# A change to a kernel

A Trainium2 kernel in raw Bass. Each change is traced through the code before it is run; then its result is given, and at the end why.

## The inputs

From the reference program:

~~~python
D_MODEL = 1024
BATCH = 1
SEQ = 256
DEPTH = 2
DEC_BATCH = 8
DEC_SEQ = 1
PAST_LEN = 256
PAGE_SIZE = 128
S5_WIDTH = D_MODEL // 4
S5_GROUP = 16
S5_GROUPS = S5_WIDTH // S5_GROUP
S5_STATE = 64
SB_HEADS = 4
SB_HEAD_DIM = 64
SB_WIDTH = SB_HEADS * SB_HEAD_DIM
SB_BLOCK = 128
SB_BIAS_INIT = -7.0
RET_WIDTH = D_MODEL - S5_WIDTH - SB_WIDTH
RET_HEADS = 4
RET_DV = RET_WIDTH // RET_HEADS
RET_DK = RET_DV // 2
RET_QK = RET_HEADS * RET_DK
RET_CHUNK = 128
ROPE_BASE = 10000.0
D_FF = 2816
CONV_W = 3
LN_EPS = 1e-5
RMS_EPS = 1e-6
ALPHA = (2.0 * DEPTH) ** 0.25
BETA = (8.0 * DEPTH) ** -0.25
SPLITS = [S5_WIDTH, SB_WIDTH, SB_WIDTH, SB_WIDTH, RET_QK, RET_QK, RET_WIDTH, RET_WIDTH]
D_IN = sum(SPLITS)
kernel_name = "hybrid_s5_stickbreak_retention_convffn_step"
F32 = jnp.float32
~~~

The reference program's inputs, by name, type and shape:

~~~text
x_prompt: float32 [1, 256, 1024]
x_sample: float32 [8, 1, 1024]
cache_k: float32 [2, 20, 128, 4, 64]
cache_v: float32 [2, 20, 128, 4, 64]
state_s5_re: float32 [2, 8, 16, 64]
state_s5_im: float32 [2, 8, 16, 64]
state_ret: float32 [2, 8, 4, 64, 128]
state_conv: float32 [2, 8, 2, 5632]
page_table: int32 [8, 2]
ln_in_g: float32 [1024]
ln_in_b: float32 [1024]
w_in: float32 [2, 1024, 2560]
s5_lambda_re: float32 [2, 16, 64]
s5_lambda_im: float32 [2, 16, 64]
s5_log_step: float32 [2, 16]
s5_b_re: float32 [2, 16, 64, 16]
s5_b_im: float32 [2, 16, 64, 16]
s5_c_re: float32 [2, 16, 16, 64]
s5_c_im: float32 [2, 16, 16, 64]
s5_d: float32 [2, 256]
s5_w_glu: float32 [2, 256, 256]
norm_a_g: float32 [2, 256]
norm_b_g: float32 [2, 256]
sb_logit_bias: float32 [2, 4]
ret_gn_g: float32 [2, 512]
ret_gn_b: float32 [2, 512]
w_out: float32 [2, 1024, 1024]
ln1_g: float32 [2, 1024]
ln1_b: float32 [2, 1024]
ffn_w_up: float32 [2, 1024, 5632]
ffn_conv_w: float32 [2, 3, 5632]
ffn_conv_b: float32 [2, 5632]
ffn_w_down: float32 [2, 2816, 1024]
ln2_g: float32 [2, 1024]
ln2_b: float32 [2, 1024]
~~~

## The kernel

This version passes the check below. Parts that the changes do not touch are left out, as marked.

~~~python
import math
from contextlib import ExitStack
import numpy as np
import concourse.bass as bass
from concourse import mybir
F32 = mybir.dt.float32
F32R = mybir.dt.float32r
ALU = mybir.AluOpType
ACT = mybir.ActivationFunctionType
P = 128
SEQ, NS = 256, 8
T = SEQ + NS
DEPTH, D_MODEL, D_FF = 2, 1024, 2816
KT = D_MODEL // P
FT = D_FF // P
HEADS, DH, DV = 4, 64, 128
# ... lines 17 to 19 left out
J = 8
HJ = J // 2
DEC = 384
U, QB_, KB, VB_, QC, KC, VC, GC = 0, 2, 4, 6, 8, 10, 12, 16
N_IN, N_OUT, N_UP = 20, KT, 2 * FT
N_DOWN = KT * FT // 8
UNITS = N_IN + N_OUT + N_UP + N_DOWN
RING = 5
RAW, RAW_UP = 3, 2
RAWS = [RAW, RAW_UP, RAW, RAW_UP]
GB = T + 2
UP = N_IN + N_OUT
SPLIT = [i for i in range(N_IN, UNITS) if not UP <= i < UP + RAW_UP]
SPLITS = len(SPLIT)
# ... lines 34 to 49 stand in the diff
for _n, _w in PER.items():
    COL[_n] = _at
    _at += _w
PER_LAYER = _at - 2 * KT
# ... lines 54 to 63 left out
def hybrid_step(nc, A, O):
    with ExitStack() as ctx:
        sems = {}
        def S(name):
            if name not in sems:
                sems[name] = ctx.enter_context(nc.semaphore(name))
            return sems[name]
# ... lines 71 to 80 left out
        hb = at("hb", [P, N_IN, T])
        work = at("work", [P, 6, HJ, T])
        hff_hi = at("hff_hi", [P, FT, T], over=("hb", 0), dt=F32R)
        hff_lo = at("hff_lo", [P, FT, T], over=("hb", FT * T), dt=F32R)
        kv = at("kv", [P, NS, PAGES, 256])
        ZT = at("ZT", [P, 2, 1600])
        Z, SPL = ZT[:, 0], ZT[:, 1]
        here[0] += 4 * (SRING * 8 * P - 3200)
        SR = at("SR", [P, NS, 2, DV])
        VBC = at("VBC", [P, NS, DV])
# ... lines 91 to 100 left out
        x_hi = at("x_hi", [P, KT, T], over=("SR", 0), dt=F32R)
        x_lo = at("x_lo", [P, KT, T], over=("SR", KT * T), dt=F32R)
# ... lines 103 to 133 left out
        lnr = at("lnr", [P, T])
# ... lines 135 to 144 left out
        qsd = at("qsd", [P, 2, NS, HEADS])
        qkd = at("qkd", [P, 2, NS, HEADS])
        prev = at("prev", [P, N_UP, 2, NS])
        spre = at("spre", [P, N_UP, NS])
        cout = at("cout", [P, N_UP, 10])
# ... lines 150 to 156 left out
        gcol = at("gcol", [P, RAW, 2])
        rnd = at("rnd", [P, 1])
        pidx = at("pidx", [1, NS * PAGES], dt=mybir.dt.int32)
        assert here[0] <= nc.sbuf_usable_end, (here[0], nc.sbuf_usable_end)
        C = {n: cst[:, i] for i, n in enumerate(CONSTS)}
        ps = ctx.enter_context(nc.psum_tensor("ps", [P, 8, 512], F32))
        def pv(L, name, i=0, n=1):
            c = L * PER_LAYER + COL[name] + i
            return vec[:, c:c + n]
        PER_LN = {"lnc": 1, "lnd": KT, "lnsq": KT, "lnmean": 1, "lnvar": 1, "lnmu2": 1,
                  "lnv": 1, "lnln": 1, "lnr": 1, "xn": KT, "zg": KT, "nmr": 1}
        def needq(eng, name, q, k):
            eng.wait_ge(S(name), q * PER_LN[name] + k)
        def needr(eng, name, q, k):
            eng.wait_ge(S(name), sum(RAWS[:q]) + k)
        class Engine:
            def __init__(self, eng, own):
                self.eng, self.own, self.n, self.last = eng, own, {}, None
            def did(self, ins, name=None):
                name = name or self.own
                ins.then_inc(S(name), 1)
                self.n[name] = self.n.get(name, 0) + 1
                self.last = (name, self.n[name])
            def settle(self):
                if self.last:
                    self.eng.wait_ge(S(self.last[0]), self.last[1])
        def need(eng, name, L, k):
# ... lines 184 to 190 stand in the diff
                "qk": 1, "trk": 1, "kd": 1, "trv": 2, "vt": 2, "trvb": 1, "vbt": 1,
                "vb": 2, "vbev": 2, "rin": 4, "ri": 4, "rstate": 1, "rso": 1, "srg": 1, "sr": 1, "qs": 5,
                "rsq": 1, "otev": 1, "rot": 1, "osamp": 1, "ro": 4, "oev": 4, "gmean": 4, "gd": 4, "gsq": 4,
                "gvar": 4, "gv1": 1, "gr": 1, "gsil": 2,
                "catc": 4, "qz0": 1, "qb": 2, "sbz": 4, "zev": 4, "sbzs": 1, "zrow": 1, "zst": 1, "zs": 1,
                "spe": 1, "spl": 1, "sbs": 4, "zsub": 4, "sbss": 1, "zsubs": 1, "zmin": 1, "wexp": 1, "w": 1,
# ... lines 197 to 203 stand in the diff
        def wait_low(eng, L, i):
            mine = [u for u in SPLIT if by_pool(u) == by_pool(i)]
            eng.wait_ge(S("w_lo_pool" if by_pool(i) else "w_lo_dve"), L * len(mine) + mine.index(i) + 1)
        def split_slot(i):
            return SPLIT.index(i) % SRING
# ... lines 209 to 215 left out
        def _(sp):
# ... lines 217 to 231 left out
            def unit(L, i):
                n = L * UNITS + i
                if n >= RING:
# ... lines 235 to 237 left out
                    else:
                        sp.wait_ge(S("used"), former + 1)
                sp.dma_start(ring[:, ring_slot(n)], A["units"][n]).then_inc(S(f"ld_w{ring_slot(n)}"), 16)
            def pages(L, what, part=0, parts=1):
                n = NS * PAGES // parts
# ... lines 243 to 246 left out
            for L in range(DEPTH):
# ... lines 248 to 261 left out
                else:
                    sp.wait_ge(S("used"), UNITS * L)
# ... lines 264 to 271 left out
                sp.dma_start(prev[:], A["prev"][L]).then_inc(S("ld_prev"), 16)
# ... lines 273 to 284 left out
        def _(pe):
# ... lines 286 to 288 left out
            def claim(bank, reader, L, k):
                if bank in holder:
                    h = holder[bank]
                    (needr if h[0] == "rawh" else needq if h[0] in PER_LN else need)(pe, *h)
                holder[bank] = (reader, L, k)
                return ps[:, bank]
# ... lines 295 to 304 left out
            def split_product(out, i, b, hi, lo, start, stop):
                wh, wl = w_hi[:, split_slot(i), b], w_lo[:, split_slot(i), b]
                mm(out, wh, hi, start=start, stop=False)
                mm(out, wh, lo, start=False, stop=False)
                return mm(out, wl, hi, start=False, stop=stop)
# ... lines 310 to 363 left out
            def s5_b(L, hf, c):
# ... lines 365 to 367 left out
                for jj in range(HJ):
                    bank = claim(4 + jj, "buev", L, 2 * hf + c + 1)
# ... lines 370 to 372 left out
            def s5_c(L, hf):
# ... lines 374 to 376 left out
                bank = claim(2, "yd", L, hf + 1)
                for c, X in enumerate((P1, P3)):
                    for jj in range(HJ):
                        ins = mm(bank[32 * jj:32 * jj + 32, 0:T], s5c[:, c, hf * HJ + jj], X[:, jj],
                                 start=(c == 0), stop=(c == 1), tile_position=(0, 32 * jj))
                E.did(ins, "s5y")
            def s5_glu(L):
                need(pe, "gelu", L, 1)
                pe.wait_ge(S("ld_wglu"), 16 * (L + 1))
                for m in range(2):
                    bank = claim(2 + m, "sig", L, 1)
# ... lines 388 to 391 left out
            def rms(L, sq, wait, reader, name, b):
                need(pe, wait, L, 1)
                bank = claim(b, reader, L, 1)
# ... lines 395 to 397 left out
            def transposes(L):
                need(pe, "in_evac", L, VC + 4 - RAW)
                for tt in range(2):
                    bank = claim(4 + tt, "vt", L, tt + 1)
                    for h in range(HEADS):
                        ins = nc.tensor.transpose(bank[:, h * P:(h + 1) * P],
                                                  hb[:, VC + h, tt * P:(tt + 1) * P], C["ident"])
# ... lines 405 to 411 stand in the diff
                            ins = mm(bank[32 * h:32 * h + 32, b * DV:(b + 1) * DV], v, C["ident"], start=True, stop=True,
                                     tile_position=(0, 32 * h))
                    E.did(ins, "vb")
            def k_transposes(L):
                need(pe, "qk", L, 1)
                bank = claim(2, "kd", L, 1)
                for tt in range(2):
                    for half in range(2):
                        ins = nc.tensor.transpose(bank[:, tt * 256 + half * P:tt * 256 + (half + 1) * P],
                                                  hb[:, KC + half, tt * P:(tt + 1) * P], C["ident"])
# ... lines 422 to 427 left out
            def ret_inner(L):
                need(pe, "qk", L, 1)
                banks = [claim(4 + h, "ri", L, h + 1) for h in range(HEADS)]
                for k0, q0, o0, o1 in ((0, 0, 0, SEQ), (P, P, SEQ, DEC)):
                    for half in range(2):
                        for h in range(HEADS):
                            r = slice(32 * h, 32 * h + 32)
                            ins = mm(banks[h][:, o0:o1], hb[r, KC + half, k0:k0 + P], hb[r, QC + half, q0:SEQ],
                                     start=(half == 0), stop=(half == 1))
                            if k0 and half:
                                E.did(ins, "rin")
            def ret_state(L):
                need(pe, "kd", L, 1)
                need(pe, "vt", L, 2)
                bank = claim(3, "rso", L, 1)
# ... lines 443 to 448 left out
            def ret_samples(L):
                need(pe, "srg", L, 1)
                need(pe, "qs", L, 5)
                bank = claim(2, "osamp", L, 1)
                for half in range(2):
                    mm(bank[:, 256:288], C["ones"], qkd[:, half].rearrange("p b h -> p (b h)"),
                       start=(half == 0), stop=(half == 1))
# ... lines 456 to 501 left out
            def sb_sample_scores(L):
                need(pe, "qb", L, 2)
                pe.wait_ge(S("ld_kv"), 16 * NS * PAGES * (2 * L + 1))
# ... lines 505 to 532 left out
            def sb_values(L):
                need(pe, "w", L, 1)
                need(pe, "vbt", L, 1)
                for ht in range(2):
                    bank = claim(6 + ht, "ybev", L, ht + 1)
                    for h in (2 * ht, 2 * ht + 1):
                        r = 64 * (h % 2)
                        o = bank[r:r + 64]
                        w0, w1 = Z[:, h * DEC:h * DEC + SEQ], Z[:, h * DEC + SEQ:(h + 1) * DEC]
# ... lines 542 to 546 left out
            def sb_sample_values(L):
                need(pe, "w", L, 1)
                pe.wait_ge(S("ld_kv"), 16 * NS * PAGES * (2 * L + 2))
# ... lines 550 to 558 left out
            def sb_values_turn(L):
                need(pe, "ysev", L, 1)
                bank = claim(3, "ybs", L, 1)
# ... lines 562 to 569 left out
            for L in range(DEPTH):
                at_ = AT[L]
                raw_first(2 * L)
                for i in range(1, RAW):
# ... lines 574 to 576 left out
                for i in range(RAW, N_IN):
                    out = claim(in_bank(i), "in_evac", L, i - RAW + 1)[:, 0:T]
                    tile8(L, i, out, lambda k: x[:, k],
                          (lambda k: need(pe, "x", L, k + 1)) if i == RAW else None)
# ... lines 581 to 596 left out
                        sb_tails(L)
                    if i == at_["c1"]:
                        s5_c(L, 1)
                    if i == at_["glu"]:
# ... lines 601 to 606 stand in the diff
                        k_transposes(L)
                    if i == at_["values"]:
                        sb_values(L)
                    if i == at_["sv"]:
# ... lines 611 to 613 left out
                    if i == at_["rt"]:
                        ret_samples_turn(L)
                    if i == at_["yt"]:
                        sb_values_turn(L)
                    if L > 0 and i == at_["vt"]:
# ... lines 619 to 625 stand in the diff
                    if i == at_["rms"]:
                        rms(L, sqa, "sqa", "rmsl", "rms", 2)
                        rms(L, sq2, "sqb", "rmsl", "rms", 3)
                    if i == at_["gvar"]:
                        gn_vars(L)
                ret_state(L)
                outs = [claim(OUT_AT[i], "z", L, i + 1)[:, 0:T] for i in range(3)]
                for k in range(KT):
                    for i in range(3):
                        if k == 0:
                            wait_low(pe, L, N_IN + i)
                        need(pe, "cat_lo_dve" if k > 3 else "cat_lo_pool", L, k % 4 + 1)
                        ins = split_product(outs[i], N_IN + i, k, cat_hi[:, k], cat_lo[:, k], k == 0, k == KT - 1)
                        if k == KT - 1:
                            E.did(ins, "used")
                for i in range(3, N_OUT):
                    out = claim(OUT_AT[i % 4], "z", L, i + 1)[:, 0:T]
                    wait_low(pe, L, N_IN + i)
                    for k in range(KT):
                        ins = split_product(out, N_IN + i, k, cat_hi[:, k], cat_lo[:, k], k == 0, k == KT - 1)
                    E.did(ins, "used")
                    if i == 3:
                        need(pe, "z", L, 1)
                        ln_shift(2 * L + 1)
# ... lines 650 to 661 stand in the diff
                    out = claim(m % 4, "z", L, 8 + m + 1)[:, 0:T]
                    for k in range(FT):
                        blk = m * FT + k
                        u = UP + N_UP + blk // 8
# ... lines 666 to 669 left out
                        ins = split_product(out, u, blk % 8, hff_hi[:, k], hff_lo[:, k], k == 0, k == FT - 1)
                        if blk % 8 == 7:
                            E.did(ins, "used")
# ... lines 673 to 678 left out
        def tile_done(eng, L, i):
            eng.wait_ge(S("used"), L * UNITS + i + 1)
        def down_done(eng, L, m):
            last = (m + 1) * FT - 1
            if last % 8 == 7:
                eng.wait_ge(S("used"), L * UNITS + UP + N_UP + last // 8 + 1)
            else:
                ends = [q for q in range(KT) if ((q + 1) * FT) % 8 != 0]
                eng.wait_ge(S("down"), L * len(ends) + ends.index(m) + 1)
        def branch_done(L, k):
            return [("cata", L, k + 1), ("catb", L, k - 1), ("catc", L, k - 3)][min(k // 2, 2)]
        def bcast(ap, shape, axis):
            return ap.unsqueeze(axis).to_broadcast(shape)
        @block.scalar
        def _(act):
            E = Engine(act, "act_step")
            f = nc.scalar.activation
            def split_hi(L, i):
                n = L * UNITS + i
                act.wait_ge(S(f"ld_w{ring_slot(n)}"), 16 * (n // RING + 1))
                if SPLIT.index(i) < SRING:
                    need(act, "sbys", L, 1)
                else:
                    former = SPLIT[SPLIT.index(i) - SRING]
                    act.wait_ge(S("used"), L * UNITS + former + 1)
                E.did(nc.scalar.copy(w_hi[:, split_slot(i)], ring[:, ring_slot(n)]), "w_hi")
# ... lines 705 to 725 left out
            def ln_scaled(q, gb, between):
# ... lines 727 to 729 left out
                for t in range(KT):
                    needq(act, "lnd", q, t + 1)
                    E.did(f(zg[:, t, 0:T], z[:, t], ACT.Identity, scale=gb[:, t:t + 1]), "zg")
# ... lines 733 to 735 left out
            def ln_in(L):
                q = 2 * L
                correction = corrections(q)
                if L == 0:
                    act.wait_ge(S("ld_vec0"), 16)
                    gb = vec[:, 0:2 * KT]
                else:
                    logs()
                    needq(act, "xn", q - 1, KT)
                    tile_done(act, L - 1, UP + N_UP - 1)
                    gb = pv(L - 1, "ln2_g", 0, 2 * KT)
# ... lines 747 to 750 left out
                ln_scaled(q, gb, between)
                correction(0)
                for t in range(KT):
                    needq(act, "xn", q, t + 1)
                    E.did(f(x[:, t], z[:, t], ACT.Identity, scale=gb[:, t:t + 1], bias=gb[:, KT + t:KT + t + 1]), "x")
                    if t == 3:
                        correction(1)
                if AT[L]["b00"] < RAW:
# ... lines 759 to 763 left out
            def ln_up(L):
                q = 2 * L + 1
                correction = corrections(q)
                gb = pv(L, "ln1_g", 0, 2 * KT)
                logs()
                needq(act, "xn", q - 1, KT)
                act.wait_ge(S("st_kv"), 16 * (L + 1))
                def between(t):
                    if t == 2:
                        split_hi(L, N_IN + 7)
                    if t in (4, 5):
# ... lines 775 to 791 stand in the diff
                if jj == 0:
                    act.wait_ge(S("turned"), L + 1)
                    need(act, "bb", L, 1)
                q, p = tabs[1]
                j = HJ + jj
                hi, lo = fhi[:, j:j + 1], flo[:, j:j + 1]
                f(p[:, jj], steps[:], ACT.Identity, scale=hi)
                f(q[:, jj], steps[:], ACT.Identity, scale=hi, bias=rnd[:])
                E.did(f(low[:, jj], steps[:], ACT.Identity, scale=lo), "turns1")
            def ln_end():
                q = 2 * DEPTH
                logs()
                needq(act, "xn", q - 1, KT)
                for t in range(KT):
                    needq(act, "lnd", q, t + 1)
                    square(q, t)
                rate(q)
                g, b = pv(DEPTH - 1, "ln2_g", 0, 8), pv(DEPTH - 1, "ln2_b", 0, 8)
                for t in range(KT):
                    needq(act, "xn", q, t + 1)
                    E.did(f(x[:, t], z[:, t], ACT.Identity, scale=g[:, t:t + 1], bias=b[:, t:t + 1]), "x")
            def s5_params(L, part):
# ... lines 814 to 820 left out
                if part == 2:
                    act.wait_ge(S("s5par_v"), 3 * L + 3)
                    f(disc[:, 5], disc[:, 4], ACT.Sin)
                    E.did(f(disc[:, 6], disc[:, 7], ACT.Sin, bias=halfpi[:], scale=-1.0), "s5par_a")
            def s5_tables(L, hf):
# ... lines 826 to 830 left out
                E.did(f(TS, TS, ACT.Sin, scale=TWO_PI_IN), "tab")
                E.did(f(TC, TC, ACT.Sin, bias=halfpi[:], scale=-TWO_PI_IN), "tab")
# ... lines 833 to 835 left out
            def s5_evac(L, hf, c):
# ... lines 837 to 839 left out
                E.did(nc.scalar.copy((BR, BI)[c], ps[:, 4:8, 0:T]), "buev")
            def sb_first(L):
                for h in range(HEADS):
                    need(act, "sbz", L, h + 1)
                    E.did(f(Z[:, h * DEC:(h + 1) * DEC], ps[:, 4 + h, 0:DEC], ACT.Identity, scale=DH ** -0.5,
                            bias=pv(L, "bias", h)), "zev")
                E.settle()
                E.did(f(SPL[:], Z[:], ACT.Abs))
            def sb_logs(L):
                logs()
                E.settle()
                E.did(f(SPL[:], SPL[:], ACT.Exp, scale=-1.0))
                E.settle()
                E.did(f(SPL[:], SPL[:], ACT.Ln, bias=1.0), "spe")
            def v_tokens(L):
                for tt in range(2):
                    need(act, "trv", L, tt + 1)
                    E.did(nc.scalar.copy(VT[:, tt], ps[:, 4 + tt]), "vt")
# ... lines 858 to 864 stand in the diff
                E.did(nc.scalar.copy(cat_hi[:, k], cat[k]), "cat_hi")
            def gate(L, p):
                need(act, "up_free", L, 2 * p + 2)
                c = conv[:, (2 * p + 1) % CSLOTS]
                E.did(f(c, c, ACT.Silu), "fs")
            def hidden_hi(L, p):
# ... lines 871 to 873 left out
                E.did(nc.scalar.copy(hff_hi[:, p], conv[:, (2 * p + 1) % CSLOTS]), "hff_hi")
# ... lines 875 to 881 left out
            for L in range(DEPTH):
                at_ = AT[L]
                ln_in(L)
                for i in range(RAW, N_IN):
                    tile_done(act, L, i)
                    if L > 0 and i == RAW:
                        act.wait_ge(S("st_kv"), 16 * L)
                    E.did(nc.scalar.copy(hb[:, i], ps[:, in_bank(i), 0:T]), "in_evac")
                    if i == 3:
                        E.settle()
                        needr(act, "rawh", 2 * L, RAW)
                        need(act, "qz0", L, 1)
                        for c in range(2):
                            r = slice(64 * c, 64 * c + 64)
                            E.did(nc.scalar.copy(qz[r, :, c:c + 103:34].rearrange("p g (b h) -> p g b h", b=2),
# ... lines 897 to 904 left out
                    if L == 0:
                        for jj in range(HJ):
                            if i == TURNS_AT[0][jj]:
                                s5_turns_up(L, jj)
                    if i == at_["ss"]:
# ... lines 910 to 912 left out
                        E.did(f(zsb[:], ps[:, 2, 0:2 * P], ACT.Identity, scale=DH ** -0.5, bias=pv(L, "biasr")), "zrow")
                    if i == at_["sc"]:
                        need(act, "zst", L, 1)
                        E.did(nc.scalar.copy(Z[:, 4 * DEC:4 * DEC + 64].rearrange("p (k r) -> p k r", r=8),
                                             sample_rows(3, 2 * P)[:, :, 0:8]), "zs")
                        sb_first(L)
                    if i == at_["vbt"]:
                        need(act, "trvb", L, 1)
                        E.did(nc.scalar.copy(VBt[:], ps[:, 3].rearrange("p (a b) -> p a b", a=2)), "vbt")
# ... lines 922 to 935 left out
                        E.did(f(yg[:], yd[:], ACT.Gelu_apprx_tanh), "gelu")
                    if i == at_["glu"]:
                        need(act, "glu", L, 2)
# ... lines 939 to 944 stand in the diff
                    if i == at_["rsq"]:
                        need(act, "rsq", L, 1)
                        E.did(nc.scalar.copy(ots[:], ps[:, 2, 0:2 * DV]), "otev")
# ... lines 948 to 951 left out
                    if i == at_["out"]:
                        split_hi(L, N_IN)
                        for h in range(HEADS):
# ... lines 955 to 961 stand in the diff
                        need(act, "ybev", L, 2)
                        need(act, "ybs", L, 1)
                        E.did(f(sq2[:], yb[:], ACT.Square), "sqb")
# ... lines 965 to 967 left out
                    if i == at_["rms"]:
                        need(act, "rms", L, 2)
                        E.did(f(rms2[:], ps[:, 2:4, 0:T], ACT.Ln, bias=eps_t[RMS_EPS]), "rmsl")
                        E.settle()
                        E.did(f(rms2[:], rms2[:], ACT.Exp, scale=-0.5), "rmsr")
                        split_hi(L, N_IN + 2)
                    if i == at_["gvar"]:
                        for k in range(4):
                            branch_hi(L, k)
                        need(act, "gvar", L, HEADS)
                        E.did(f(rg[:], ps[:, 4:8, 0:T], ACT.Ln, bias=eps_t[LN_EPS]), "gv1")
                        E.settle()
                        E.did(f(rg[:], rg[:], ACT.Exp, scale=-0.5), "gr")
# ... lines 981 to 985 left out
                split_hi(L, N_IN + 3)
# ... lines 987 to 989 left out
                E.did(nc.scalar.copy(RSO[:], ps[:, 3, 0:2 * DV].rearrange("p (a b) -> p a b", a=2)), "rso")
                for u in (N_IN + 4, N_IN + 5, N_IN + 6):
# ... lines 992 to 995 left out
                for i in range(N_UP):
                    if i < RAW_UP:
                        needr(act, "rawh", 2 * L + 1, i + 1)
                    else:
                        tile_done(act, L, UP + i)
                    source = hraw[:, i] if i < RAW_UP else ps[:, i % 4, 0:T]
# ... lines 1002 to 1005 left out
                    E.did(f(conv[:, i % CSLOTS], source, ACT.Identity,
                            scale=pv(L, "cw2", i), bias=pv(L, "cb", i)), "fc")
# ... lines 1008 to 1028 left out
        def _(dve):
            E = Engine(dve, "dve_step")
            tt, ts, stt = nc.vector.tensor_tensor, nc.vector.tensor_scalar, nc.vector.scalar_tensor_tensor
# ... lines 1032 to 1056 left out
            def raw_sum(q, i):
                E.did(tt(raw_out(q, i), ps[:, i, 0:T], lnr[:], ALU.mult))
            def raw_add(q, i):
                needr(dve, "rawv", q, i + 1)
                E.settle()
                E.did(tt(raw_out(q, i), raw_out(q, i), sqt[:, i], ALU.add), "rawh")
            def ln_rate(q):
                needq(dve, "lnmu2", q, 1)
                needq(dve, "lnvar", q, 1)
                E.settle()
                E.did(tt(lnr[:], ps[:, 6, 0:T], rs2[:], ALU.subtract), "lnv")
            def ln_center(q, t0, t1):
                mean = bcast(ps[:, 5, 0:T], [P, t1 - t0, T], 1)
                E.did(tt(z[:, t0:t1], z[:, t0:t1], mean, ALU.subtract))
            def ln_nmr(q):
                needq(dve, "lnr", q, 1)
                E.settle()
                E.did(stt(rs2[:], ps[:, 5, 0:T], -1.0, lnr[:], ALU.mult, ALU.mult), "nmr")
            def ln_xn(t):
                E.did(tt(z[:, t], z[:, t], lnr[:], ALU.mult), "xn")
            def ln_tail_in(L):
                q = 2 * L
                ln_rate(q)
                needq(dve, "zg", q, KT)
                needq(dve, "lnsq", q, KT)
                ln_center(q, 0, 3)
                raw_columns(q, 0)
                ln_nmr(q)
# ... lines 1085 to 1087 left out
                ln_center(q, 3, KT)
# ... lines 1089 to 1092 left out
                for i in range(1, RAW):
                    raw_columns(q, i)
                    raw_sum(q, i)
                    if i == 1:
                        raw_add(q, i)
            def ln_tail_up(L):
# ... lines 1099 to 1121 stand in the diff
                low(KT - 1)
                for i in range(RAW_UP):
                    if i > 0:
                        raw_columns(q, i)
                        raw_sum(q, i)
                    raw_add(q, i)
            def ln_tail(q):
                needq(dve, "lnmu2", q, 1)
                needq(dve, "lnsq", q, 4)
                def center(t0, t1):
                    mean = bcast(ps[:, 5, 0:T], [P, t1 - t0, T], 1)
# ... lines 1133 to 1135 left out
                needq(dve, "lnvar", q, 1)
                E.did(tt(lnr[:], ps[:, 6, 0:T], rs2[:], ALU.subtract), "lnv")
                needq(dve, "lnsq", q, KT)
                center(2, 5)
                needq(dve, "lnr", q, 1)
                E.settle()
                for t in range(5):
                    E.did(tt(z[:, t], z[:, t], lnr[:], ALU.mult), "xn")
                center(5, KT)
                E.settle()
                for t in range(5, KT):
                    E.did(tt(z[:, t], z[:, t], lnr[:], ALU.mult), "xn")
            def split_lo(L, i):
                need(dve, "w_hi", L, SPLIT.index(i) + 1)
                slot = split_slot(i)
                E.did(tt(w_lo[:, slot], ring[:, ring_slot(L * UNITS + i)], w_hi[:, slot].bitcast(F32), ALU.subtract),
                      "w_lo_dve")
# ... lines 1153 to 1158 left out
            def s5_rates(L):
                dve.wait_ge(S("ld_s5in"), 16 * (L + 1))
                E.did(ts(lr, lr, -1e-4, None, ALU.min), "s5par_v")
# ... lines 1162 to 1298 left out
            def rotary(L):
# ... lines 1300 to 1304 left out
                E.did(tt(P2[:], qk, bcast(rope[:, 1], [P, 4, T], 1), ALU.mult))
                E.settle()
                E.did(tt(qk, qk, bcast(rope[:, 0], [P, 4, T], 1), ALU.mult))
# ... lines 1308 to 1310 left out
                E.did(tt(halves[:, :, 1], halves[:, :, 1], turned[:, :, 0], ALU.add), "qk")
                E.settle()
                for h in range(HEADS):
                    r = slice(32 * h, 32 * h + 32)
                    E.did(ts(qsd[r, :, :, h], hb[r, QC:QC + 2, SEQ:T], DH ** -0.5, None, ALU.mult), "qs")
                E.settle()
                E.did(tt(qkd[:], qsd[:], bcast(hb[:, KC:KC + 2, SEQ:T], [P, 2, NS, HEADS], 3), ALU.mult), "qs")
            def sample_out(L):
                need(dve, "in_evac", L, VC + 4 - RAW)
# ... lines 1320 to 1325 left out
                E.did(tt(o, o, turned, ALU.add), "osamp")
# ... lines 1327 to 1341 left out
            def ret_states(L, samples):
                need(dve, "srg", L, 1)
                need(dve, "vbev", L, 2)
                for b in samples:
                    for ht in range(2):
# ... lines 1347 to 1352 stand in the diff
            mask = bcast(C["mask"], [P, HEADS, P], 1)
            def sb_second(L):
                need(dve, "spe", L, 1)
                E.did(stt(SPL[:], Z[:], 0.0, SPL[:], ALU.max, ALU.add))
# ... lines 1357 to 1360 left out
            def sb_third(L):
# ... lines 1362 to 1368 left out
                E.did(ts(Z[:], Z[:], 0.0, None, ALU.min), "zmin")
# ... lines 1370 to 1386 left out
            def sb_cat(L):
                need(dve, "rmsr", L, 1)
                for t in range(2):
                    E.did(stt(hb[:, QB_ + t], yb[:, t], pv(L, "norm_b_g", t), rms2[:, 1], ALU.mult, ALU.mult), "catb")
            def gn_center(L):
                for h in range(HEADS):
                    need(dve, "gmean", L, h + 1)
# ... lines 1394 to 1415 left out
            def residual(L, first, i):
                bank = ps[:, OUT_AT[i % 4] if first else i % 4, 0:T]
                tile_done(dve, L, N_IN + i) if first else down_done(dve, L, i)
                E.did(stt(z[:, i], x[:, i], ALPHA, bank, ALU.mult, ALU.add), "z")
            s5_rates(0)
            needq(dve, "lnc", 0, 1)
# ... lines 1422 to 1431 left out
            for L in range(DEPTH):
# ... lines 1433 to 1457 left out
                ret_inner(L)
                keys_decayed(L)
                s5_out(L)
# ... lines 1461 to 1468 stand in the diff
                gn_scale(L)
                gn_out(L, 0)
                gn_out(L, 1)
                branch_lo(L, 4)
                gn_out(L, 2)
                branch_lo(L, 5)
                gn_out(L, 3)
# ... lines 1476 to 1493 stand in the diff
                        needq(dve, "lnc", 2 * L + 1, 1)
                        ln_diff(2 * L + 1, 0)
                        ln_diff(2 * L + 1, 1)
                    if i >= 2:
# ... lines 1498 to 1506 stand in the diff
                    bank, c = hraw[:, i] if i < RAW_UP else ps[:, i % 4], conv[:, i % CSLOTS]
                    E.settle()
                    E.did(cp(cout[:, i], bank[:, SEQ - 2:T]))
                    E.did(stt(c[:, 1:SEQ], bank[:, 0:SEQ - 1], pv(L, "cw1", i), c[:, 1:SEQ], ALU.mult, ALU.add))
                    E.did(tt(c[:, SEQ:T], c[:, SEQ:T], spre[:, i], ALU.add))
                    E.settle()
                    E.did(stt(c[:, 2:SEQ], bank[:, 0:SEQ - 2], pv(L, "cw0", i), c[:, 2:SEQ], ALU.mult, ALU.add),
                          "up_free")
                    if i % 2 == 1 and i >= 3:
                        gated(L, i // 2 - 1)
                    if not by_pool(UP + i + 4):
                        split_lo(L, UP + i + 4)
                gated(L, FT - 1)
                done = 0
                for d in range(N_DOWN):
                    if d >= 1 and L + 1 < DEPTH:
                        if d <= len(S5_PARTS):
                            S5_PARTS[d - 1](L + 1)
                        elif d in PHASES_AT:
                            s5_phases(L + 1, 0, PHASES_AT.index(d))
                    if 4 <= d + 3 < N_DOWN and not by_pool(UP + N_UP + d + 3):
                        split_lo(L, UP + N_UP + d + 3)
                    while done < KT and (FT * (done + 1) - 1) // 8 == d:
# ... lines 1530 to 1532 left out
                        if i == 3:
                            needq(dve, "lnc", 2 * L + 2, 1)
# ... lines 1535 to 1542 left out
        def _(pool):
            E = Engine(pool, "pool_step")
            tt = nc.gpsimd.tensor_tensor
            def ln_squares(q):
                for t in range(1, KT - 1):
                    needq(pool, "lnsq", q, t + 1)
# ... lines 1549 to 1551 left out
            def split_lo(L, i):
                need(pool, "w_hi", L, SPLIT.index(i) + 1)
                slot = split_slot(i)
                E.did(tt(w_lo[:, slot], ring[:, ring_slot(L * UNITS + i)], w_hi[:, slot].bitcast(F32), ALU.subtract),
                      "w_lo_pool")
# ... lines 1557 to 1560 left out
            for L in range(DEPTH):
# ... lines 1562 to 1571 left out
                pool.dma_start(O["convprev"][L], prev[:, :, 1]).then_inc(S("st_prev"), 16)
# ... lines 1573 to 1579 left out
                pool.dma_start(O["conv"][L], cout[:]).then_inc(S("st_conv"), 16)
# ... lines 1581 to 1584 left out
                if L + 1 < DEPTH:
                    pool.wait_ge(S("used"), UNITS * (L + 1))
# ... lines 1587 to 1692 left out
~~~

## The check

Each version is built for the chip and then run in the instruction-level simulator with its race detector on. The run must end, and the outputs must be finite and agree with the reference within bounds. A version can fail by a data race, a semaphore race, a deadlock, NaN or inf, wrong values, a read of memory that it has not written, or a refusal by the build. The simulator fills memory that was never written with NaN and refuses most reads of bytes that still belong to an earlier tile. The race detector takes semaphore waits and drains, with what follows from them, as order. Queue order serves between TensorE's matmuls and transposes, except in the row-tile case below; on another engine it does not order a compute instruction's write after an earlier compute instruction's read, whatever the distance. It also counts as data races, when nothing orders them, two engines on one PSUM bank and 32-partition quadrant, reads included; two matmuls from different row tiles of one tiling mode into one bank and quadrant; and two Pool instructions in which different Q7 cores both read or both write the same 16 partitions, the cores being counted from each operand's start partition. A wait on an engine's compute instruction covers its earlier compute instructions. Most reads of SBUF or PSUM bytes last written under another tensor's name are refused, padding included.

## Change 1, to the kernel above

~~~diff
--- before.py
+++ after.py
@@ -34,16 +34,18 @@
 SRING = 4
 OUT_BANK = [4, 5, 6, 7]
 OUT_AT = [1, 2, 0, 3]
+VB_BANK = [6, 2]
+X_DVE = [0, 4]
 CSLOTS = 8
 S5_ACT = [5, 6, 8]
 PHASES_AT = [10, 12, 14, 16]
 TURNS_AT = [[5, 6, 6, 7], [16, 17, 18, 19]]
 AT = [{"b00": 5, "b01": 6, "ss": 6, "sc": 7, "tab": 8, "vbt": 8, "b10": 9, "b11": 10, "c0": 10, "logs": 10, "srg": 12,
        "tails": 14, "c1": 15, "glu": 16, "inner": 17, "kt": 17, "values": 17, "sv": 17, "rsq": 17, "vt": 16,
-       "rt": 18, "yt": 18, "out": 18, "vb": 18, "gmean": 18, "rms": 18, "gvar": 18},
+       "rt": 18, "yt": 18, "out": 18, "vb": 16, "gmean": 18, "rms": 18, "gvar": 18},
       {"b00": 2, "b01": 3, "ss": 4, "tab": 4, "sc": 5, "b10": 6, "b11": 7, "c0": 7, "logs": 7, "vbt": 8, "srg": 12,
        "tails": 10, "c1": 11, "glu": 13, "inner": 13, "kt": 13, "values": 14, "sv": 14, "rsq": 14, "vt": 15,
-       "rt": 15, "yt": 15, "out": 16, "vb": 17, "gmean": 17, "rms": 17, "gvar": 18}]
+       "rt": 15, "yt": 15, "out": 16, "vb": 16, "gmean": 17, "rms": 17, "gvar": 18}]
 PER = {"norm_a_g": 2, "norm_b_g": 2, "gn_g": 4, "gn_b": 4, "ln1_g": 8, "ln1_b": 8, "ln2_g": 8,
        "ln2_b": 8, "s5_d": 2, "cw0": N_UP, "cw1": N_UP, "cw2": N_UP, "cb": N_UP, "bias": HEADS, "biasr": 1}
 COL, _at = {}, 2 * KT
@@ -184,7 +186,7 @@
             eng.wait_ge(S(name), L * PERL[name] + k)
         def in_bank(i):
             return i if i < RAW else (i + 1) % 2
-        PERL = {"in_evac": N_IN - RAW, "x": KT, "xo": KT // 2, "turns1": HJ, "lnacc1": 2,
+        PERL = {"in_evac": N_IN - RAW, "x": KT, "turns1": HJ, "lnacc1": 2,
                 "lnacc2": 2,  "z": 16, "bb": 1, "tph": 2, "tab": 4, "cneg": 1, "bu": 4, "buev": 4,
                 "s5rd": 2, "s5x": 2, "s5y": 2, "yd": 2, "gelu": 1,
                 "glu": 2, "sig": 1, "ya": 1, "sqa": 1, "rms": 2, "rmsl": 1, "rmsr": 1, "cata": 2,
@@ -197,7 +199,7 @@
                 "sby": 2, "ybev": 2, "sbys": 1, "ysev": 1, "yst": 1, "ybs": 1, "sqb": 1, "catb": 2,
                 "cat_hi": KT, "cat_lo_pool": 4, "cat_lo_dve": 4, "up_free": N_UP, "fc": N_UP, "fs": FT, "prod": FT,
                 "hff_hi": FT, "hff_lo": FT, "spre": 1,
-                "xe": KT // 2, "x_hi": KT, "x_lo": KT,
+                "xe": len(X_DVE), "xo": KT - len(X_DVE), "x_hi": KT, "x_lo": KT,
                 "w_hi": SPLITS, "used": UNITS}
         def by_pool(i):
             return i in (N_IN, N_IN + 1) or (i >= UP + N_UP and i % 2 == 0)
@@ -405,7 +407,7 @@
                     E.did(ins, "trv")
             def v_samples(L):
                 for half in range(2):
-                    bank = claim(2 + half, "vbev", L, half + 1)
+                    bank = claim(VB_BANK[L] + half, "vbev", L, half + 1)
                     for b in range(4):
                         for h in range(HEADS):
                             v = hb[:, VC + h, SEQ + 4 * half + b:SEQ + 4 * half + b + 1].to_broadcast([P, 32])
@@ -601,6 +603,8 @@
                         s5_glu(L)
                     if L == 0 and i == at_["vt"]:
                         transposes(L)
+                    if L == 0 and i == at_["vb"]:
+                        v_samples(L)
                     if i == at_["inner"]:
                         ret_inner(L)
                     if i == at_["kt"]:
@@ -619,7 +623,7 @@
                         transposes(L)
                     if i == at_["out"]:
                         ret_out(L)
-                    if i == at_["vb"]:
+                    if L > 0 and i == at_["vb"]:
                         v_samples(L)
                     if i == at_["gmean"]:
                         gn_means(L)
@@ -650,12 +654,20 @@
                 raw_first(2 * L + 1)
                 for i in range(1, RAW_UP):
                     raw_next(2 * L + 1, i)
-                for i in range(RAW_UP, N_UP):
+                pair = (RAW_UP, RAW_UP + 1)
+                outs = [claim(i % 4, "up_free", L, i + 1)[:, 0:T] for i in pair]
+                for k in range(KT):
+                    need(pe, "x_lo", L, k + 1)
+                    for i, out in zip(pair, outs):
+                        if k == 0:
+                            wait_low(pe, L, UP + i)
+                        ins = split_product(out, UP + i, k, x_hi[:, k], x_lo[:, k], k == 0, k == KT - 1)
+                        if k == KT - 1:
+                            E.did(ins, "used")
+                for i in range(RAW_UP + 2, N_UP):
                     out, u = claim(i % 4, "up_free", L, i + 1)[:, 0:T], UP + i
                     wait_low(pe, L, u)
                     for k in range(KT):
-                        if i == RAW_UP:
-                            need(pe, "x_lo", L, k + 1)
                         ins = split_product(out, u, k, x_hi[:, k], x_lo[:, k], k == 0, k == KT - 1)
                     E.did(ins, "used")
                 for m in range(KT):
@@ -775,17 +787,21 @@
                         split_hi(L, UP + RAW_UP + t - 4)
                 ln_scaled(q, gb, between)
                 act.wait_ge(S("st_sr"), 16 * (L + 1))
+                x_act = [t for t in range(KT) if t not in X_DVE]
                 def upper(t):
-                    if t % 2 == 0:
-                        need(act, "xe", L, t // 2 + 1)
+                    if t in X_DVE:
+                        need(act, "xe", L, X_DVE.index(t) + 1)
                     else:
-                        act.wait_ge(S("xo"), L * KT // 2 + t // 2 + 1)
+                        need(act, "xo", L, x_act.index(t) + 1)
                     E.did(nc.scalar.copy(x_hi[:, t], x[:, t]), "x_hi")
-                for t in range(1, KT, 2):
-                    needq(act, "xn", q, t + 1)
-                    E.did(f(x[:, t], z[:, t], ACT.Identity, scale=gb[:, t:t + 1], bias=gb[:, KT + t:KT + t + 1]), "xo")
-                    upper(t - 1)
-                    upper(t)
+                for p in range(0, KT, 2):
+                    for t in (p, p + 1):
+                        if t in x_act:
+                            needq(act, "xn", q, t + 1)
+                            E.did(f(x[:, t], z[:, t], ACT.Identity, scale=gb[:, t:t + 1],
+                                    bias=gb[:, KT + t:KT + t + 1]), "xo")
+                    upper(p)
+                    upper(p + 1)
                 for i in range(RAW_UP):
                     correction(i)
             def s5_turns_up(L, jj):
@@ -858,7 +874,7 @@
             def v_spread(L):
                 for half in range(2):
                     need(act, "vb", L, half + 1)
-                    E.did(nc.scalar.copy(VBC[:, 4 * half:4 * half + 4], ps[:, 2 + half].rearrange("p (b e) -> p b e", b=4)),
+                    E.did(nc.scalar.copy(VBC[:, 4 * half:4 * half + 4], ps[:, VB_BANK[L] + half].rearrange("p (b e) -> p b e", b=4)),
                           "vbev")
             def branch_hi(L, k):
                 need(act, *branch_done(L, k))
@@ -939,6 +955,8 @@
                         E.did(f(sg[:], ps[:, 2:4, 0:T], ACT.Sigmoid), "sig")
                     if L == 0 and i == at_["vt"]:
                         v_tokens(L)
+                    if L == 0 and i == at_["vb"]:
+                        v_spread(L)
                     if i == at_["sv"]:
                         need(act, "sbys", L, 1)
                         E.did(nc.scalar.copy(ysb[:], ps[:, 3].rearrange("p (a b) -> p a b", a=2)), "ysev")
@@ -955,7 +973,7 @@
                             need(act, "ro", L, h + 1)
                             E.did(nc.scalar.copy(Oh[:, h, 0:SEQ], ps[:, OUT_BANK[h], 0:SEQ]), "oev")
                         split_hi(L, N_IN + 1)
-                    if i == at_["vb"]:
+                    if L > 0 and i == at_["vb"]:
                         v_spread(L)
                     if i == at_["gmean"]:
                         logs()
@@ -1099,23 +1117,29 @@
                 q = 2 * L + 1
                 needq(dve, "zg", q, KT)
                 needq(dve, "lnsq", q, KT)
-                needq(dve, "lnmu2", q, 1)
+                ln_rate(q)
                 ln_center(q, 0, 5)
-                ln_rate(q)
-                ln_center(q, 5, KT)
-                ln_nmr(q)
+                needq(dve, "lnr", q, 1)
+                E.settle()
                 g, b = pv(L, "ln1_g", 0, 8), pv(L, "ln1_b", 0, 8)
                 def low(t):
                     need(dve, "x_hi", L, t + 1)
                     E.did(tt(x_lo[:, t], x[:, t], x_hi[:, t].bitcast(F32), ALU.subtract), "x_lo")
                 for t in range(0, KT, 2):
                     ln_xn(t)
+                    if t == 4:
+                        dve.wait_ge(S(rest[0]), rest[1])
                     ln_xn(t + 1)
-                    needq(dve, "xn", q, t + 1)
-                    E.did(ts(x[:, t], z[:, t], g[:, t:t + 1], b[:, t:t + 1], ALU.mult, ALU.add), "xe")
-                    if t > 0:
+                    if t in X_DVE:
+                        needq(dve, "xn", q, t + 1)
+                        E.did(ts(x[:, t], z[:, t], g[:, t:t + 1], b[:, t:t + 1], ALU.mult, ALU.add), "xe")
+                    if t == 0:
+                        ln_center(q, 5, KT)
+                        rest = E.last
+                    else:
                         low(t - 2)
                         low(t - 1)
+                ln_nmr(q)
                 raw_columns(q, 0)
                 raw_sum(q, 0)
                 low(KT - 2)
@@ -1347,6 +1371,17 @@
                         last = b == NS - 1 and ht == 1
                         E.did(stt(SR[:, b, ht], VBC[:, b], hb[:, KC + ht, SEQ + b:SEQ + b + 1], SR[:, b, ht],
                                   ALU.mult, ALU.add), "sr" if last else None)
+            def conv_prev(L):
+                dve.wait_ge(S("ld_prev"), 16 * (L + 1))
+                if L > 0:
+                    dve.wait_ge(S("st_conv"), 16 * L)
+                w0 = bcast(pv(L, "cw0", 0, N_UP), [P, N_UP, NS], 2)
+                w1 = bcast(pv(L, "cw1", 0, N_UP), [P, N_UP, NS], 2)
+                c10 = cout[:, :, 2:10]
+                E.did(tt(spre[:], prev[:, :, 0], w0, ALU.mult))
+                E.did(tt(c10, prev[:, :, 1], w1, ALU.mult))
+                E.settle()
+                E.did(tt(spre[:], spre[:], c10, ALU.add), "spre")
             def diagonals(buf):
                 v = buf[:, 0:4 * DEC].rearrange("p (h c) -> p h c", h=HEADS)
                 return v[:, :, 0:P], v[:, :, SEQ:DEC]
@@ -1461,8 +1496,10 @@
                 sb_out(L)
                 sample_out(L)
                 sb_sample_out(L)
+                ret_states(L, range(NS // 2))
+                conv_prev(L)
                 gn_center(L)
-                ret_states(L, range(NS // 2))
+                ret_states(L, range(NS // 2, NS))
                 s5_cat(L)
                 sb_cat(L)
                 split_lo(L, N_IN + 2)
@@ -1476,18 +1513,7 @@
                 branch_lo(L, 6)
                 branch_lo(L, 7)
                 split_lo(L, N_IN + 3)
-                ret_states(L, range(NS // 2, NS))
                 split_lo(L, N_IN + 4)
-                dve.wait_ge(S("ld_prev"), 16 * (L + 1))
-                if L > 0:
-                    dve.wait_ge(S("st_conv"), 16 * L)
-                w0 = bcast(pv(L, "cw0", 0, N_UP), [P, N_UP, NS], 2)
-                w1 = bcast(pv(L, "cw1", 0, N_UP), [P, N_UP, NS], 2)
-                c10 = cout[:, :, 2:10]
-                E.did(tt(spre[:], prev[:, :, 0], w0, ALU.mult))
-                E.did(tt(c10, prev[:, :, 1], w1, ALU.mult))
-                E.settle()
-                E.did(tt(spre[:], spre[:], c10, ALU.add), "spre")
                 for i in range(N_OUT):
                     residual(L, True, i)
                     if i == 2:
@@ -1498,9 +1524,8 @@
                         ln_diff(2 * L + 1, i)
                     if i in (0, 2, 3):
                         split_lo(L, N_IN + max(i + 4, 5))
-                    if i == 6:
-                        split_lo(L, UP + RAW_UP)
-                split_lo(L, UP + RAW_UP + 1)
+                    if i in (5, 6):
+                        split_lo(L, UP + RAW_UP + i - 5)
                 ln_tail_up(L)
                 for i in range(N_UP):
                     need(dve, "fc", L, i + 1)
~~~

### Trace

1. Hunks in order.
- Constants: `VB_BANK = [6, 2]`, `X_DVE = [0, 4]`; `vb` moves 18→16 in layer 0 and 17→16 in layer 1.
- `PERL`: `xo` becomes 6 and `xe` 2.
- PE: `v_samples` uses banks 6/7 in layer 0 and 2/3 in layer 1; the layer-0 call stands after `transposes`. Up tiles 2 and 3 interleave over k in banks 2 and 3.
- ACT: `ln_up` computes six x tiles and splits all eight; `v_spread` reads the matching banks and is called earlier.
- DVE: `ln_tail_up` reorders rate, centering, `xn` and `nmr`; `conv_prev` becomes a function called before `gn_center`; both `ret_states` halves stand before `gn_center`; `split_lo(UP+2)` moves to i=5 and `split_lo(UP+3)` to i=6.

2. Layer 0, i=16 on PE: tile 16 in bank (16+1)%2=1, `s5_glu` in 2/3, `transposes` in 4/5, then `v_samples` in 6/7. Is `hb[:, VC + h]` complete? `transposes` waited `in_evac` 12+4-3=13, which is tiles 3..15, covering 12..15. `v_samples` runs after it on PE; in layer 1, vt=15 precedes vb=16. The data is ready.

3. Can banks 6/7 still be in use? `claim(VB_BANK[L] + half, "vbev", L, half + 1)` waits on the recorded holder. At i=17 `ret_inner` claims 4..7 and so waits `vbev` 1 and 2 before overwriting 6/7, after which `sb_values` claims 6/7 through `ri`. ACT reads `ps[:, VB_BANK[L] + half]`, the same index. The matmuls are column tiles `(0, 32 * h)` on one row tile, each a complete product with start=True, so no partial sum is lost to a cleared written bit. No bank conflict appears. In layer 0, banks 2/3 keep their own holder chain up to `rms`.

4. Do ACT and PE form a cycle at i=16? ACT evacuates tile 16, performs the sigmoid, copies `vt`, then waits `vb`. PE does glu, transposes and v_samples in that same order. The preceding holders of 6/7 come from the tails stage at 14, whose claims are left out; `transposes` already demands their neighbours in 4/5. No printed edge leads back to tile 17.

5. Layer 1, i=16: PE performs `ret_out`, then claims 2/3. Their latest users are `ret_samples` at 14 (bank 2) and `sb_values_turn` at 15 (bank 3), read on DVE in `sample_out` and `sb_sample_out` (`osamp` and `ybs` side). DVE runs those before `ret_states`, which waits `vbev` 2. ACT at 16 does `out` (needing `ro`), then `v_spread`. `gn_center` needs `gmean` at 17, later on PE, and now follows `ret_states`: the direction agrees. No loop.

6. VBC aliasing. SR holds 2048 words and VBC 1024; `x_hi` plus `x_lo` cover 4224 words from SR's start. For layer 1, the layer-0 x_hi/x_lo readers are up tiles, long finished before `tile_done(act, 1, 16)`. For the same layer, ACT waits `st_sr` before x_hi. `sr` is raised at b=7, ht=1, still the last trip, so both halves' VBC reads are covered. Whether another left-out tensor overlays VBC at i=16 of layer 0 cannot be decided.

7. `conv_prev` earlier. It waits `ld_prev` 16(L+1) and, in layer 1, `st_conv` 16. Could SP still be blocked? The `prev` load stands at the layer-body level after the `used` wait for the previous layer, with further lines after it; any units before it are not printed, but the old wait also preceded every output residual. `spre` and `c10` are written, settled, then added. The later `cp(cout[:, i], ...)` comes after many settles. In layer 1, `spre`'s previous reads are followed by settles in the up loop. Operands are DVE on SBUF, unchanged.

8. Splits. SPLIT index of UP+2 is 8, slot 0, former N_IN+4; UP+3 is 9, slot 1, former N_IN+5. DVE at i=5 waits `w_hi` 9. ACT performs it in `between(4)`, needing `lnd` 5. By i=5 the `ln_diff` calls have given at least 5 and, if printed order holds, 6. At i=6 ACT's t=5 needs `lnd` 6. PE has finished N_IN+5 because residual 5 waited for it. Ring: UP+2=30 follows 25 and UP+3=31 follows 26; their low splits were at i=0 and i=2. Increment order stays 5, 6, 7, UP+2, UP+3, matching `wait_low`.

9. `ln_tail_up`. `ln_rate` waits `lnmu2` and `lnvar` before `ln_center(q, 0, 5)` reads bank 5, so the removed `lnmu2` wait is still present inside it. Then `lnr` is waited and a settle covers the centering. Trip t=0: xn 0, xn 1, wait `xn` 1, xe 1, center 5..7, `rest` recorded. Trip t=2: xn 2, 3, then low 0, 1. Trip t=4: xn 4 uses a tile centered in the first group; is xn 5 safe? `dve.wait_ge(S(rest[0]), rest[1])` precedes it, and `rest` is the `dve_step` tuple from `did`. Trip t=6: xn 6, 7, low 4, 5. `nmr` follows, so a bank-5 claimant waiting on it also covers the second centering.

10. ACT side. `x_act` = [1,2,3,5,6,7]. p=0: xn 2, xo 1, upper(0) needs xe 1, upper(1) needs xo 1. p=2: xn 3, 4, xo 2, 3. p=4: xn 6, xo 4, upper(4) needs xe 2. p=6: xo 5, 6. DVE's low(1) needs x_hi 2, requiring only xn 2 and xe 1; low(3) needs xn 4; low(5) needs xn 6 and xe 2. All are already issued. Six and two per layer match PERL, so layer 1 thresholds 7.. and 3.. are exact.
Is `x` read safely? `low` reads ACT's x only after `x_hi`, which itself waited on `xo`. `correction`, which consumes `nmr`, comes after every upper on ACT, so the delayed `nmr` holds up nothing DVE waits for earlier.

11. Interleaved up pair. Claims of banks 2 and 3 wait z of i=5 and i=7 (`OUT_AT` 2 and 3), both before the tail. Each bank keeps its own start at k=0 and stop at k=7; separate banks, so the written bits do not interact, as the Trainium skill's PSUM page states that a first matmul clears only its own bank. At k=0 `wait_low` is taken for both units; `used` rises for UP+2 then UP+3 on PE, whose matmuls complete in order by the TensorE page. The following loop starts at 4.

12. Weighing: bank, count and centering suspicions close. The riskiest new access is xn on z tile 5 after the split centering, closed by the `rest` wait; next is layer 0's bank 6/7 use, closed by `claim`. What remains open is only a left-out overlay of VBC or SP ordering. The forecast is a pass.

Verdict before the run: it passes the check (chance of passing: 83 in 100).

### Result

The version passed the check. It also gave the right result on a Trainium2 chip.

## Why change 1 passed

A near version failed with a data race:

~~~text
RaceCondition: Single-core race (core 0)
READ(z_70) without proper synchronization with prior op WRITE(z_70) which is DVE instruction #259, but this READ is only synchronized with DVE instructions through #258.
Prior Instruction I-8550 : DVE TensorTensor out=[dt.float32@z_70_set+1320:[[2112, 128], [1, 792]]] in=[dt.float32@z_70_set+1320:[[2112, 128], [1, 792]], dt.float32@ps_set+2560:[[4096, 128], [0, 3], [1, 264]]] op=AluOpType.subtract  update:S[dve_step]++1
[cut]
~~~

From that version to this one:

~~~diff
--- before.py
+++ after.py
@@ -1128,4 +1128,6 @@
                 for t in range(0, KT, 2):
                     ln_xn(t)
+                    if t == 4:
+                        dve.wait_ge(S(rest[0]), rest[1])
                     ln_xn(t + 1)
                     if t in X_DVE:
@@ -1134,4 +1136,5 @@
                     if t == 0:
                         ln_center(q, 5, KT)
+                        rest = E.last
                     else:
                         low(t - 2)
~~~

The easiest place to break is `z` tile 5 in `ln_tail_up`. The change centres tiles 5 to 7 only in trip t=0, after `xn` 0, `xn` 1 and `xe` 0. Trip t=4 then runs `ln_xn(t + 1)`, which reads tile 5.

The near version had no wait there. Its message names the write: a subtract at `z_70_set+1320` (5 × 264) over 792 = 3 × 264 elements, with the mean at `ps_set+2560` (5 × 512). That is `ln_center(q, 5, KT)`. The reader is likely `ln_xn(5)`; the message does not name its instruction.

Coverage ended at #258, likely the `xe` write of tile 0, issued just before #259. `low(0)` and `low(1)` wait for `x_hi` 1 and 2, and ACT's chain behind those needs only `xn` 2 and `xe` 1, all older than the centring.

`rest = E.last` records the centring's `dve_step` count, and `dve.wait_ge(S(rest[0]), rest[1])` waits for it, which also covers tiles 6 and 7.

The deciding rule is the check's: waits and drains give order, and the message shows it applied within DVE. The Vector page also says its DRAIN does not make a same-engine read-after-write safe, though it measured one intervening op removing staleness. Several ops intervene here; the near version on a chip is not run.

The trace in hindsight. Step 9 decided it: it asked whether `xn` 5 is safe and closed that with the `rest` wait, the line the near version lacks.

Step 1 is false in "both `ret_states` halves stand before `gn_center`". Only `range(NS // 2)` does; `range(NS // 2, NS)` follows `gn_center(L)`. Step 5's order still holds, since the first half already waits for `vbev` 2.

Step 4 rested on left-out claims for banks 6/7, step 6 on left-out overlays of VBC, step 7 on left-out SP lines, and step 8 on the hidden body of `ln_scaled`. Step 10 took the use of `nmr` in `correction` from unprinted lines. The pass settles these for the simulator; the separate chip run gave the right result.

To carry over. When part of an in-place update is moved into the loop that consumes it, find the first trip that reads the late part and check that a wait covers that write; waits on another engine's results may reach only older instructions.
